# A change to a kernel

A Trainium2 kernel in raw Bass. Each change is traced through the code before it is run; then its result is given, and at the end why.

## The inputs

From the reference program:

~~~python
D_MODEL = 1024
BATCH = 1
SEQ = 256
DEPTH = 1
PLE_DIM = 256
GMLP_WIDTH = 1024
GMLP_GROUPS = 8
GMLP_CHUNK = 128
MOBA_HEADS = 8
MOBA_HEAD_DIM = 128
MOBA_WIDTH = MOBA_HEADS * MOBA_HEAD_DIM
MOBA_BLOCK = 256
MOBA_TOPK = 3
MOBA_QCHUNK = 32
REL_BUCKETS = 32
REL_MAX_DISTANCE = 1024
PEER_HEADS = 8
PEER_N_KEYS = 128
PEER_N_EXPERTS = PEER_N_KEYS * PEER_N_KEYS
PEER_TOPK = 16
PEER_KEY_DIM = 256
PEER_KEY_HALF = PEER_KEY_DIM // 2
PEER_TOK_CHUNK = 128
IN_WIDTHS = (GMLP_WIDTH, GMLP_WIDTH, MOBA_WIDTH, MOBA_WIDTH, MOBA_WIDTH, D_MODEL, D_MODEL)
IN_TOTAL = sum(IN_WIDTHS)
LN_EPS = 1e-5
NEG_INF = -1e30
_first_inputs = first_inputs
_narrow_inputs = first_inputs
DEPTH_2 = 2
N_MIXERS = 3
HEAD_DIM = 64
N_HEADS = D_MODEL // HEAD_DIM
D_FF = 4 * D_MODEL
ROPE_THETA = 10000.0
NORM_EPS = 1e-6
NEG_INF_2 = -1e30
NSA_KV_GROUPS = 4
NSA_CMP_LEN = 32
NSA_CMP_STRIDE = 16
NSA_CMP_HIDDEN = 4 * HEAD_DIM
NSA_SEL_LEN = 64
NSA_TOP_N = 16
NSA_WINDOW = 512
NSA_SEL_QBLOCK = 32
def setup_inputs(seed=0):
    out = dict(first_inputs(seed))
    for name, value in second_inputs(seed + 1).items():
        if name != "x":
            out[name + "_2"] = value
    for name, value in third_inputs(seed + 2).items():
        if name != "x":
            out[name + "_3"] = value
    return out
def setup_inputs(seed=0):
    import zlib
    import numpy as np
    out = dict(_drawn_inputs(seed))
    spreads = {}
    factors = {'norm_g_2': 8.0,
     'nsa_cmp_pos_2': 6.475,
     'fox_b_f_2': 3.433,
     'c_3': 3.462,
     'ada_w_3': 3.309,
     'ada_b_3': 8.0,
     'norm1_w_3': 8.0,
     'norm2_w_3': 8.0,
     'final_norm_w_3': 7.536,
     'm_w_in_3': 7.485,
     'm_i_bias_3': 24.396,
     'm_f_bias_3': 8.0,
     'm_conv_w_3': 8.0,
     'm_conv_b_3': 64.0,
     'm_norm_w_3': 8.0,
     'm_w_out_3': 7.55,
     'h_w_in_3': 6.355,
     'h_norm_w_3': 64.0,
     'h_w_out_3': 6.298,
     'ffn_w_gate_3': 6.019,
     'ffn_w_up_3': 5.619,
     'ffn_w_down_3': 5.657,
     'moe_router_3': 8.0,
     'moe_w_gate_3': 8.0,
     'moe_w_up_3': 7.524,
     'moe_w_down_3': 7.494}
    for name, (base, spread) in spreads.items():
        noise = np.random.default_rng([zlib.crc32(name.encode()), seed]).standard_normal(out[name].shape)
        drawn = base * np.exp(spread * noise) if base else spread * noise
        out[name] = jnp.asarray(drawn.astype(out[name].dtype))
    for name, factor in factors.items():
        out[name] = (out[name] * factor).astype(out[name].dtype)
    return out
~~~

## The kernel

This version passes the check below. Parts that the changes do not touch are left out, as marked.

~~~python
import math
from contextlib import ExitStack, contextmanager
import concourse.bass as bass
import numpy as np
from concourse import mybir
F32 = mybir.dt.float32
F32R = mybir.dt.float32r
BF16 = mybir.dt.bfloat16
U32 = mybir.dt.uint32
ALU = mybir.AluOpType
ACT = mybir.ActivationFunctionType
AX = mybir.AxisListType
P = 128
TOKENS = 256
TT = TOKENS // P
D = 1024
DK = D // P
CHUNK = 4096
RING = 4
# ... lines 20 to 24 left out
TRI = 3 * P
HEADS_A, HEADS_B, HEADS_C = 8, 16, 8
KEYS, TOPK, PEER_HEADS = 128, 16, 8
GROUPS, REP, HD = 4, 4, 64
N_CMP, CMP_LEN, CMP_STRIDE = 15, 32, 16
FFN_TILES, EXPERTS, EXPERT_TILES = 22, 8, 11
EXTRA = 3
SLOTS = EXPERTS + EXTRA
# ... lines 33 to 49 left out
BAND = 32
# ... lines 51 to 76 left out
    def product(w, step=WIDE):
# ... lines 78 to 90 left out
    rows = [_k_major(a["ada_w_3"][layer][:, n:n + WIDE]) for layer in range(2) for n in range(0, 6 * D, WIDE)]
# ... lines 92 to 136 left out
    gate, up, down = (a[n][0] for n in ("moe_w_gate_3", "moe_w_up_3", "moe_w_down_3"))
# ... lines 138 to 148 left out
    bias = np.concatenate([toeplitz[:, :P, :P], toeplitz[:, P:, :]], 2).transpose(1, 0, 2).reshape(P, -1)
# ... lines 150 to 154 left out
    w2k = np.concatenate([w2[0], w2[0]], 2).transpose(1, 0, 2).reshape(P, -1)
# ... lines 156 to 191 left out
def spread(ap, axis, n):
    shape = list(ap.shape)
    return ap.unsqueeze(axis).broadcast_to(shape[:axis] + [n] + shape[axis:])
class Chain:
    def __init__(self, eng, sem):
        self.eng, self.sem, self.n = eng, sem, 0
# ... lines 198 to 202 left out
    def __init__(self, dram, widths, ring, loaded, used, row_used):
        self.dram, self.widths, self.ring, self.loaded, self.used, self.row_used = dram, widths, ring, loaded, used, row_used
        self.rows = []
        self.asked = 0
        self.taken = 0
        self.pending = False
        self.early = []
# ... lines 210 to 246 left out
    def wait(self, eng, c, turn=None):
# ... lines 248 to 254 left out
class Parts:
    SLOTS = 4
    def __init__(self, stream, kinds, hi, lo, high_ready, split, block_used):
        self.stream, self.hi, self.lo = stream, hi, lo
        self.high_ready, self.split, self.block_used = high_ready, split, block_used
        self.blocks = [(stream.taken + n, kind, q) for n, kind in enumerate(kinds) if kind != "." for q in range(4)]
        self.n_high = self.n_low = self.n_used = 0
# ... lines 262 to 287 left out
        c, _, q = self.blocks[b]
# ... lines 289 to 302 left out
def build(nc, d, widths, offsets):
    ctx = ExitStack()
    with ctx:
# ... lines 306 to 309 left out
        def sbuf(name, shape, dt=F32, mem=ctx):
            return mem.enter_context(buffer(name, shape, dt))
# ... lines 312 to 314 left out
        def signals(*names):
            stage[0] += 1
            sems = [nc.alloc_semaphore(f"{n}_{stage[0]}") for n in names]
# ... lines 318 to 321 left out
        ring = sbuf("ring", [P, RING, CHUNK])
# ... lines 323 to 326 left out
        ident = sbuf("ident", [P, P])
        ones = sbuf("ones", [P, TOKENS])
        mask = sbuf("mask", [P, TRI])
# ... lines 330 to 334 left out
        ps = ctx.enter_context(nc.psum_tensor("ps", [P, 8, WIDE], F32))
        loaded = [ctx.enter_context(nc.semaphore(f"chunk_loaded_{i}")) for i in range(RING)]
        quarter_loaded = [ctx.enter_context(nc.semaphore(f"quarter_loaded_{i}")) for i in range(3)]
        used = ctx.enter_context(nc.semaphore("chunk_used"))
        row_used = ctx.enter_context(nc.semaphore("row_used"))
# ... lines 340 to 350 left out
        def product_t(pe, rhs, blocks, at, ready, freed, banks=4):
# ... lines 352 to 458 left out
        def keep_warm(pe, n, bank):
            columns = ones[:].bitcast(BF16)
            for _ in range(n):
                pe.matmul(ps[:, bank, :], columns[:, 0:P], columns, start=True, stop=True, skip_group_check=True)
# ... lines 463 to 527 left out
        def layer_norm(dve, step, y, g, b, out, var_ready, rstd_ready, between=lambda n: None):
# ... lines 529 to 550 left out
            def __init__(self, sems, xhat):
                self.rooted, self.inverted, self.scaled = sems
                self.xhat = xhat
# ... lines 554 to 566 left out
            def __init__(self, gain, x_parts, sems, mem, bias=None, xhat=None, whole=True):
                self.gain, self.parts, self.whole = gain, x_parts, whole
                self.bias = (lambda b: 0.0) if bias is None else bias
                self.direct = not whole or bias is None
                self.inverted, self.scaled, self.turned, self.turned_read, self.act_hi, self.part_hi, self.ready = sems
                self.xhat = sbuf("xhat", [P, D], mem=mem)[:] if xhat is None else xhat[:, 1, :]
                self.order = (0, 2, 4, 6, 1, 3, 5, 7) if self.direct else range(DK)
# ... lines 574 to 643 left out
        def mixers(mem):
# ... lines 645 to 716 left out
            with signals("rel_loaded", "mixed", "mixed_read", "gated") as (rel_loaded, mixed, mixed_read, gated), \
# ... lines 718 to 742 left out
                def _(pool):
                    for g in range(8):
                        pool.wait_ge(mixed_read, g + 1)
                        pool.tensor_tensor(uT[:, g, :], uT[:, g, :], gate[:, g % 2, :], ALU.mult).then_inc(gated, 1)
            rel = p_rel["rel"].rearrange("p (h n) -> p h n", h=HEADS_A)
            scale = float(P) ** -0.5
            def scores(pe, i):
                for a in range(2):
                    h = 2 * i + a
                    pe.matmul(ps[:, a, 0:P], qT[:, h, 0:P], kT[:, h, 0:P], start=True, stop=True)
                    last = pe.matmul(ps[:, a, P:TRI], qT[:, h, P:TOKENS], kT[:, h, :], start=True, stop=True)
                return last
            def logits(dve, i, out):
                return dve.scalar_tensor_tensor(out, ps[:, 0:2, 0:TRI], scale, rel[:, 2 * i:2 * i + 2, :], ALU.mult, ALU.add)
# ... lines 757 to 762 left out
            with signals("g_ready", "g_read", "t_ready", "t_read", "summed", "part_hi", "part_ready", "u_ready",
# ... lines 764 to 767 left out
                    weighed, normed, turned, turned_read, *sems), ExitStack() as own:
# ... lines 769 to 790 left out
                def _(act):
                    for at in range(2 * DK):
                        out, bias = (gaT, "b_ga") if at < DK else (gbT, "b_gb")
# ... lines 794 to 798 left out
                        act.activation(out[:, at % DK, :], ps[:, at % 4, 0:TOKENS], ACT.Sigmoid,
                                       bias=col(bias, at % DK)).then_inc(g_read, 1)
# ... lines 801 to 847 left out
                def _(dve):
                    step = Chain(dve, dve_step)
                    weights.low(dve, 40)
                    def add_to_x(at, t):
                        o = x[:, t, at * WIDE:at * WIDE + WIDE]
                        return dve.scalar_tensor_tensor(o, o, ALPHA, bank_n(at)[:, t, :], ALU.mult, ALU.add,
                                                        accum_out=row_sum[:, t, at:at + 1])
# ... lines 855 to 878 left out
        class HeadsT:
            SIGNALS = ("o_high_ready", "o_ready")
            def __init__(self, parts):
                self.parts = parts
# ... lines 883 to 888 left out
                               ACT.Copy).then_inc(self.high_ready, 1)
            def low(self, dve, b):
                dve.wait_ge(self.high_ready, b + 1)
                o = slice(2 * b, 2 * b + 2)
                dve.tensor_tensor(self.parts[1][:, o, :], ps[:, 4 + b, :].rearrange("p (k n) -> p k n", k=2),
# ... lines 894 to 977 stand in the diff
                    if i:
                        self.keep(act, i - 1)
                    if i == n - 2:
                        act.wait_ge(self.weighted, n // 4)
# ... lines 982 to 985 left out
                act.wait_ge(self.weighted, 3 * n // 4)
                mixer.high(act, 2)
                weights.high(act, 4)
                act.wait_ge(self.weighted, n)
# ... lines 990 to 996 stand in the diff
        def attention(*parts):
            own = Attention(*parts)
            with signals(*Attention.SIGNALS) as sems, ExitStack() as mem:
                own.begin(sems, mem)
                block = mem.enter_context(nc.Block())
                @block.tensor
# ... lines 1003 to 1014 left out
        def feed_forward(kind, tiles, act_func, x_parts, gates=1, starts=True, stops=True, scale_by=None, work=None,
                         normalise=None, ahead=None, rows=None):
# ... lines 1017 to 1027 left out
            with signals("up_ready", "acted", "scaled_ready", "full_ready", "high_ready", "hidden_ready", "down_done",
# ... lines 1029 to 1041 left out
                norm = None if normalise is None else normalise(norm_sems, mem)
# ... lines 1043 to 1057 left out
                def run(eng, step, n, times=1):
                    span = turn * times
                    turns = max((n - head) // span, 0) if rows is None else 0
# ... lines 1061 to 1122 left out
                    def step(j, i=None):
                        up(j + 1, i)
                        down(j, i)
                        if i is None and rows_until(j):
                            sum_rows(rows_until(j))
# ... lines 1128 to 1150 left out
                    def step(j, i=None):
                        if kind == "peer" and j % GROUP == 1 and j > GROUP and j < tiles - KEPT + GROUP:
                            next_gates(j)
                        act.wait_ge(summed, later(j + 1, i))
                        act.activation(act_out[:, j % 2, :], sums[:, j % 2, :] if gates == 1 else sums[:, j % 2, 0, :],
                                       act_func).then_inc(acted, 1)
                        if i is not None or j + 2 < tiles:
                            split_up(j + 2, i)
                        if i is not None or j + 1 < tiles:
                            split_down(j + 1, i)
# ... lines 1161 to 1801 left out
        def post_norm(g, mixer=None, beside=None, attend=None, scratch=None):
            with signals("n_ready", "n_read", "squared", "rooted", "inverted", "y_weighed", "x_ready", "x_squared",
# ... lines 1804 to 1812 left out
                if mixer is not None:
# ... lines 1814 to 1816 left out
                    attend.begin(own_sems[len(mixer.SIGNALS):], own)
# ... lines 1818 to 1826 left out
                if mixer is not None:
# ... lines 1828 to 1839 left out
                    def _(act):
# ... lines 1841 to 1847 left out
                        act.activation(first_half[:], squares[:, :, 0], ACT.Identity, bias=eps_rms[:]).then_inc(squared, 1)
                        for t in range(TT):
# ... lines 1850 to 1852 left out
                            act.activation(y_root[:, t:t + 1], squares[:, t, 1:2], ACT.Sqrt, bias=first_half[:, t:t + 1]).then_inc(rooted, 1)
                            square_x(act, x_ready, junk, t, x_squared, turn.rooted)
                    @block.vector
                    def _(dve):
# ... lines 1857 to 1865 left out
                        dve.tensor_tensor(weighed_y[:, :, 0:WIDE], bank_n(0), spread(g[:, 0:WIDE], 1, TT), ALU.mult).then_inc(y_weighed, 1)
# ... lines 1867 to 1886 left out
                def _(act):
                    for t in range(TT):
# ... lines 1889 to 1892 left out
                        act.activation(y_root[:, t:t + 1], squares[:, t, 0:1], ACT.Sqrt, bias=eps_rms[:]).then_inc(rooted, 1)
# ... lines 1894 to 1911 left out
        def nsa(mem):
            buf, p = params("nsa", mem)
            x_parts = token_parts(mem)
            with ExitStack() as mix:
                n_rope = 14
                qk = sbuf("qk", [P, n_rope, TOKENS], mem=mix)
                v_cmp_t = sbuf("v_cmp_t", [P, 2, TOKENS], mem=mix)
                v_tok = sbuf("v_tok", [P, TT, 2, GROUPS, HD], mem=mix)
                branch = sbuf("branch", [P, TT, 16, 3], mem=mix)
                rot = sbuf("rot", [P, P], mem=mix)
                shift = sbuf("shift", [P, TOKENS], mem=mix)
# ... lines 1923 to 1928 stand in the diff
                with signals("params_loaded", "t_ready", "t_read", "n_ready", "n_read", "pool_step", "rot_made", "rotated", "with_sin",
                             "with_cos", "paired", "pairs_copied", *PARTS, *PreNorm.SIGNALS) as (
                        params_loaded, t_ready, t_read, n_ready, n_read, pool_step, rot_made, rotated, with_sin,
                        with_cos, paired, pairs_copied, *sems), ExitStack() as own:
                    pairs = n_rope // 2
# ... lines 1934 to 1936 left out
                    block = own.enter_context(nc.Block())
# ... lines 1938 to 1943 left out
                    def _(pe):
# ... lines 1945 to 1965 left out
                        for a in range(2):
                            for g in range(GROUPS):
                                half = g % 2
                                lanes = slice(half * HD, half * HD + HD)
# ... lines 1970 to 1998 left out
                    def _(dve):
# ... lines 2000 to 2002 left out
                        def sin(n):
# ... lines 2004 to 2006 left out
                            dve.tensor_tensor(part_sin[:, n % 2], ps[:, 6 + n % 2, :].rearrange("p (b n) -> p b n", b=2),
                                              spread(p["sin"], 1, 2), ALU.mult).then_inc(with_sin, 1)
# ... lines 2009 to 2016 left out
                        dve.tensor_copy(v_tok[:].rearrange("p t a g n -> p t (a g n)"), bank_n(0)).then_inc(n_read, 1)
# ... lines 2018 to 2028 left out
                    def _(pool):
# ... lines 2030 to 2051 left out
                        for n in range(pairs):
                            o = qk[:, 2 * n:2 * n + 2, :]
                            pool.wait_ge(with_sin, n + 1)
                            pool.tensor_tensor(o, o, spread(p["cos"], 1, 2), ALU.mult).then_inc(with_cos, 1)
                            pool.wait_ge(with_cos, 2 * n + 1)
                            pool.tensor_tensor(o, o, part_sin[:, n % 2], ALU.add).then_inc(with_cos, 1)
                hid_nat = sbuf("hid_nat", [GROUPS * N_CMP, 2, 2, P], mem=cmp)
                hid = sbuf("hid", [P, 2, 2, GROUPS, N_CMP], mem=cmp)
                hid_heads = sbuf("hid_heads", [P, 2, 16, N_CMP], mem=cmp)
                k_cmp = sbuf("k_cmp", [P, GROUPS, N_CMP], mem=cmp)
                v_cmp = sbuf("v_cmp", [P, 2, 8, HD], mem=cmp)
                rows = 8 * N_CMP
                w2k = p["w2k"].rearrange("p (a n) -> p a n", a=2)
                w2v = p["w2v"].rearrange("p (a n) -> p a n", a=2)
                prob = sbuf("prob_cmp", [P, TT, 16, N_CMP], mem=cmp)
                prob_t = sbuf("prob_cmp_t", [P, 2, TOKENS], mem=cmp)
                cmp_top = sbuf("cmp_top", [P, TT, 16], mem=cmp)
                n_hid = GROUPS * N_CMP
                def q_of(h, t0, t1):
                    g, r = h // REP, h % REP
# ... lines 2072 to 2080 stand in the diff
                    @block.tensor
                    def _(pe):
                        def turn_hidden(a):
                            pe.wait_ge(hid_done, a + 1)
                            for n in range(2):
                                last = pe.transpose(ps[:, 6, (2 * a + n) * n_hid:(2 * a + n + 1) * n_hid], hid_nat[:, a, n, :],
                                                    ident[0:n_hid, 0:n_hid])
                            last.then_inc(hid_turned, 1)
# ... lines 2089 to 2095 stand in the diff
                            pe.wait_ge(k_kept, 1)
                            for t in range(TT):
                                for b in range(2):
                                    for r in range(REP):
                                        at = (b * REP + r) * N_CMP
                                        for half in range(2):
                                            g = 2 * b + half
# ... lines 2103 to 2166 stand in the diff
                            for g in range(GROUPS):
                                at = g // 2 * REP * N_CMP
                                last = dve.scalar_tensor_tensor(
                                    o[:, g * REP:g * REP + REP, :],
                                    ps[:, t + 2 * (g % 2), at:at + REP * N_CMP].rearrange("p (h c) -> p h c", h=REP), HD ** -0.5,
                                    spread(cmp_mask[:, t, :], 1, REP), ALU.mult, ALU.add)
# ... lines 2173 to 2178 stand in the diff
                            step(dve.tensor_reduce(cmp_top[:, t, :], o, AX.X, ALU.add))
                            step(dve.reciprocal(cmp_top[:, t, :], cmp_top[:, t, :]))
# ... lines 2181 to 2224 stand in the diff
            post_norm(p["post2"])
        def fox(mem, buf_end):
            buf, p = params("fox", mem)
            x_parts = token_parts(mem)
            with ExitStack() as mix:
                qT = sbuf("qT", [P, DK, TOKENS], mem=mix)
                kT = sbuf("kT", [P, DK, TOKENS], mem=mix)
                v = sbuf("v", [P, TT, D], mem=mix)
                decay = sbuf("decay", [P, TT, HEADS_B], mem=mix)
# ... lines 2234 to 2238 left out
                with signals("params_loaded", "t_ready", "t_read", "n_ready", "n_read", "act_step", "dve_step", "summed",
# ... lines 2240 to 2254 left out
                    def _(pe):
# ... lines 2256 to 2266 left out
                        last.then_inc(turned, 1)
# ... lines 2268 to 2288 left out
                    def _(act):
# ... lines 2290 to 2294 left out
                        for at in range(n_t):
                            act.wait_ge(t_ready, at + 1)
                            if at == 4:
                                act.activation(forget[:, 0], ps[0:HEADS_B, 0, 0:TOKENS], ACT.Identity,
                                               bias=col("b_f", rows=HEADS_B)).then_inc(t_read, 1)
# ... lines 2300 to 2302 left out
                            act.activation(out, ps[:, at % 4, 0:TOKENS], ACT.Copy,
                                           scale=HD ** -0.5 if b < DK else 1.0).then_inc(t_read, 1)
                            weights.high(act, b + 5)
                            if at == 7:
                                act.wait_ge(act_step, 1)
                                act.activation(forget[:, 1], forget[:, 1], ACT.Exp, scale=-1.0).then_inc(act_step, 1)
                                act.wait_ge(act_step, 2)
                                act.activation(forget[:, 1], forget[:, 1], ACT.Ln, bias=1.0).then_inc(act_step, 1)
                        weights.high(act, 23)
                        act.wait_ge(turned, 1)
# ... lines 2313 to 2316 left out
                    def _(dve):
# ... lines 2318 to 2332 left out
                        for n in range(pairs):
                            dve.wait_ge(repeated, n + 1)
                            got = ps[:, n % 4, :].rearrange("p (b n) -> p b n", b=2)
# ... lines 2336 to 2350 left out
                def scores(pe, i):
                    for t in range(TT):
                        for a in range(2):
                            lanes = slice(a * HD, a * HD + HD)
                            last = pe.matmul(ps[:, a, t * P:TRI if t else P], qT[lanes, i, t * P:t * P + P], kT[lanes, i, 0:(t + 1) * P],
                                             start=True, stop=True)
                    return last
                def logits(dve, i, out):
                    for a in range(2):
                        h = 2 * i + a
                        for t, o, n in ((0, 0, P), (1, P, TOKENS)):
                            last = dve.scalar_tensor_tensor(out[:, a, o:o + n], ps[:, a, o:o + n], decay[:, t, h:h + 1],
                                                            key_bias[:, h, o:o + n], ALU.add, ALU.add)
                    return last
# ... lines 2365 to 2371 left out
        def add_gated(gate, mixer=None, beside=None):
# ... lines 2373 to 2461 left out
            def __init__(self, layer, gates):
                self.rows = [layer * 12 + piece * 2 + half for piece in (2, 5) for half in range(2)]
                self.gates = [gate[:, half * WIDE:half * WIDE + WIDE] for gate in gates for half in range(2)]
# ... lines 2465 to 2478 left out
            def __init__(self, shifts, gates, gain):
                super().__init__(0, gates)
                self.shifts, self.gain = shifts, gain
# ... lines 2482 to 2509 left out
            def __init__(self, o, gate, first_w, parts):
                self.o, self.gate, self.first_w, self.parts = o, gate, first_w, parts
# ... lines 2512 to 2639 left out
                    def scores(p):
                        for h in (2 * p, 2 * p + 1):
                            half = slice(h % 2 * HD, h % 2 * HD + HD)
                            q, k = qkT[half, h // 2, :], qkT[half, 4 + h // 2, :]
                            pe.matmul(ps[:, h % 2, 0:P], q[:, 0:P], k[:, 0:P], start=True, stop=True)
                            pe.matmul(ps[:, h % 2, P:TRI], q[:, P:TOKENS], k, start=True, stop=True).then_inc(scored, 1)
# ... lines 2646 to 3096 left out
                        def out(t, h):
                            return ps[:, 4 + 2 * t + h // 4, h % 4 * P:h % 4 * P + P]
# ... lines 3099 to 3176 left out
                buf_last = chunk(tiles + 1)[:, 0:max(o + w for o, w in offsets["last"].values())]
# ... lines 3178 to 3276 left out
                    def turn_hidden(g):
                        pe.wait_ge(hid_ready, g + 1)
                        pe.transpose(turned_bank, hid[:, g % 2, :], ident[:]).then_inc(turned, 1)
# ... lines 3280 to 3583 left out
            def gate(n):
                return gates[n][:]
# ... lines 3586 to 3628 left out
~~~

## The check

Each version is built for the chip and then run in the instruction-level simulator with its race detector on. The run must end, and the outputs must be finite and agree with the reference within bounds. A version can fail by a data race, a semaphore race, a deadlock, NaN or inf, wrong values, a read of memory that it has not written, or a refusal by the build. The simulator fills memory that was never written with NaN and refuses most reads of bytes that still belong to an earlier tile.

## Change 1, to the kernel above

~~~diff
--- before.py
+++ after.py
@@ -894,84 +894,129 @@
                                   self.parts[0][:, o, :], ALU.subtract).then_inc(self.ready, 2)
         class Attention:
             SIGNALS = ("scored", "scores_read", "biased", "exped", "probs_ready", "probs_turned", "turned_copied", "weighted", "dve_step")
-            def __init__(self, n, scores, logits, values, out, fresh, gate=None):
+            SOONER = ("sooner_scored", "sooner_read", "sooner_biased", "sooner_exped", "sooner_ready", "sooner_turned", "sooner_copied")
+            def __init__(self, n, scores, logits, values, out, fresh, gate=None, sooner=0):
                 self.n, self.scores, self.logits, self.values, self.out = n, scores, logits, values, out
                 self.fresh, self.gate = fresh, gate
                 self.part = (slice(0, P), slice(P, TRI))
+                self.sooner, self.turned_sooner = sooner, max(sooner - 2, 0)
+                self.ring = max(sooner, 3)
+            def make(self, mem):
+                self.prob = sbuf("prob", [P, self.ring, 2, TRI], mem=mem)
+                self.prob_t = sbuf("prob_t", [P, 2, 2, TRI], mem=mem)
+                self.top = sbuf("top", [P, 2, TT, 2], mem=mem)
+                self.total = sbuf("total", [P, 2, TT, 2], mem=mem)
             def begin(self, sems, mem):
                 (self.scored, self.scores_read, self.biased, self.exped, self.probs_ready, self.probs_turned, self.turned_copied,
                  self.weighted, self.dve_step) = sems
-                self.prob = sbuf("prob", [P, 3, 2, TRI], mem=mem)
-                self.prob_t = sbuf("prob_t", [P, 2, 2, TRI], mem=mem)
-                self.top = sbuf("top", [P, 2, TT, 2], mem=mem)
-                self.total = sbuf("total", [P, 2, TT, 2], mem=mem)
+                if not self.sooner:
+                    self.make(mem)
+            def begin_sooner(self, sems):
+                (self.sooner_scored, self.sooner_read, self.sooner_biased, self.sooner_exped, self.sooner_ready, self.sooner_turned,
+                 self.sooner_copied) = sems
+            def scores_sooner(self, pe, i, banks):
+                if i:
+                    pe.wait_ge(self.sooner_read, i)
+                self.scores(pe, i, banks).then_inc(self.sooner_scored, 1)
+            def logits_sooner(self, dve, i, banks):
+                dve.wait_ge(self.sooner_scored, i + 1)
+                self.logits(dve, i, self.prob[:, i], banks).then_inc(self.sooner_read, 1)
+                dve.wait_ge(self.sooner_read, i + 1)
+                self.peaks(dve, i).then_inc(self.sooner_biased, 1)
+            def exps_sooner(self, act, i):
+                act.wait_ge(self.sooner_biased, i + 1)
+                self.exponents(act, i).then_inc(self.sooner_exped, 1)
+            def normalise_sooner(self, dve, step, i):
+                dve.wait_ge(self.sooner_exped, i + 1)
+                self.normalise(dve, step, i).then_inc(self.sooner_ready, 1)
+            def turn_sooner(self, pe, i):
+                pe.wait_ge(self.sooner_ready, i + 1)
+                if i:
+                    pe.wait_ge(self.sooner_copied, i)
+                self.turns(pe, i).then_inc(self.sooner_turned, 1)
+            def keep_sooner(self, act, i):
+                act.wait_ge(self.sooner_turned, i + 1)
+                act.activation(self.prob_t[:, i % 2], ps[:, 2:4, 0:TRI], ACT.Copy).then_inc(self.sooner_copied, 1)
+            def peaks(self, dve, i):
+                for t in range(TT):
+                    last = dve.tensor_reduce(self.top[:, i % 2, t, :], self.prob[:, i % self.ring, :, self.part[t]], AX.X, ALU.max, negate=True)
+                return last
+            def exponents(self, act, i):
+                for t in range(TT):
+                    for a in range(2):
+                        o = self.prob[:, i % self.ring, a, self.part[t]]
+                        last = act.activation(o, o, ACT.Exp, bias=self.top[:, i % 2, t, a:a + 1],
+                                              accum_out=self.total[:, i % 2, t, a:a + 1])
+                return last
+            def normalise(self, dve, step, j):
+                total, part = self.total, self.part
+                step(dve.reciprocal(total[:, j % 2], total[:, j % 2]))
+                if self.gate is not None:
+                    step(dve.tensor_tensor(total[:, j % 2], total[:, j % 2], self.gate(j), ALU.mult))
+                for t in range(TT):
+                    o = self.prob[:, j % self.ring, :, part[t]]
+                    last = dve.tensor_tensor(o, o, spread(total[:, j % 2, t, :], 2, part[t].stop - part[t].start), ALU.mult)
+                return last
+            def turns(self, pe, j):
+                for a in range(2):
+                    for b in range(3):
+                        last = pe.transpose(ps[:, 2 + a, b * P:b * P + P], self.prob[:, j % self.ring, a, b * P:b * P + P], ident[:])
+                return last
+            def value_products(self, pe, j):
+                for s in range(TT):
+                    for a in range(2):
+                        to = self.out(j, a)
+                        last = pe.matmul(to if s == 0 else to[:, P:TOKENS], self.values(j, a, s),
+                                         self.prob_t[:, j % 2, a, 0:TOKENS] if s == 0 else self.prob_t[:, j % 2, a, TOKENS:TRI],
+                                         start=(s == 0 and self.fresh(j, a)), stop=True, skip_group_check=True)
+                return last
             def products(self, pe, fill=lambda pe, place: None):
-                n, prob, prob_t = self.n, self.prob, self.prob_t
-                for i in range(-1, n + 2):
+                n, sooner, copied = self.n, self.sooner, self.turned_sooner
+                for i in range(sooner - 1, n + 2):
                     if i + 1 < n:
-                        if i >= 0:
-                            pe.wait_ge(self.scores_read, i + 1)
+                        if i >= sooner:
+                            pe.wait_ge(self.scores_read, i + 1 - sooner)
                         self.scores(pe, i + 1).then_inc(self.scored, 1)
                         fill(pe, i + 1)
-                    j = i - 2
-                    if j >= 0:
+                    for j in range(copied) if sooner and i == sooner - 1 else (i - 2,) if i >= 2 else ():
                         if i >= n:
                             fill(pe, i)
-                        pe.wait_ge(self.turned_copied, j + 1)
-                        for s in range(TT):
-                            for a in range(2):
-                                to = self.out(j, a)
-                                last = pe.matmul(to if s == 0 else to[:, P:TOKENS], self.values(j, a, s),
-                                                 prob_t[:, j % 2, a, 0:TOKENS] if s == 0 else prob_t[:, j % 2, a, TOKENS:TRI],
-                                                 start=(s == 0 and self.fresh(j, a)), stop=True, skip_group_check=True)
-                        last.then_inc(self.weighted, 1)
+                        if j >= copied:
+                            pe.wait_ge(self.turned_copied, j + 1 - copied)
+                        self.value_products(pe, j).then_inc(self.weighted, 1)
                     j = i - 1
                     if 0 <= j < n:
-                        pe.wait_ge(self.probs_ready, j + 1)
-                        for a in range(2):
-                            for b in range(3):
-                                last = pe.transpose(ps[:, 2 + a, b * P:b * P + P], prob[:, j % 3, a, b * P:b * P + P], ident[:])
-                        last.then_inc(self.probs_turned, 1)
+                        if j >= sooner:
+                            pe.wait_ge(self.probs_ready, j + 1 - sooner)
+                        self.turns(pe, j).then_inc(self.probs_turned, 1)
             def softmax(self, dve):
-                n, prob, top, total, part = self.n, self.prob, self.top, self.total, self.part
+                n, sooner = self.n, self.sooner
                 step = Chain(dve, self.dve_step)
-                for i in range(n + 1):
+                for i in range(sooner, n + 1):
                     if i < n:
-                        dve.wait_ge(self.scored, i + 1)
-                        if i >= 3:
-                            dve.wait_ge(self.probs_turned, i - 2)
-                        self.logits(dve, i, prob[:, i % 3]).then_inc(self.scores_read, 1)
-                        dve.wait_ge(self.scores_read, i + 1)
-                        for t in range(TT):
-                            last = dve.tensor_reduce(top[:, i % 2, t, :], prob[:, i % 3, :, part[t]], AX.X, ALU.max, negate=True)
-                        last.then_inc(self.biased, 1)
+                        dve.wait_ge(self.scored, i + 1 - sooner)
+                        if i - self.ring >= self.turned_sooner:
+                            dve.wait_ge(self.probs_turned, i - self.ring + 1 - self.turned_sooner)
+                        self.logits(dve, i, self.prob[:, i % self.ring]).then_inc(self.scores_read, 1)
+                        dve.wait_ge(self.scores_read, i + 1 - sooner)
+                        self.peaks(dve, i).then_inc(self.biased, 1)
                     j = i - 1
-                    if j >= 0:
-                        dve.wait_ge(self.exped, j + 1)
-                        step(dve.reciprocal(total[:, j % 2], total[:, j % 2]))
-                        if self.gate is not None:
-                            step(dve.tensor_tensor(total[:, j % 2], total[:, j % 2], self.gate(j), ALU.mult))
-                        for t in range(TT):
-                            o = prob[:, j % 3, :, part[t]]
-                            last = dve.tensor_tensor(o, o, spread(total[:, j % 2, t, :], 2, part[t].stop - part[t].start), ALU.mult)
-                        last.then_inc(self.probs_ready, 1)
+                    if j >= sooner:
+                        dve.wait_ge(self.exped, j + 1 - sooner)
+                        self.normalise(dve, step, j).then_inc(self.probs_ready, 1)
             def exps(self, act, i):
-                act.wait_ge(self.biased, i + 1)
-                for t in range(TT):
-                    for a in range(2):
-                        o = self.prob[:, i % 3, a, self.part[t]]
-                        last = act.activation(o, o, ACT.Exp, bias=self.top[:, i % 2, t, a:a + 1],
-                                              accum_out=self.total[:, i % 2, t, a:a + 1])
-                last.then_inc(self.exped, 1)
+                act.wait_ge(self.biased, i + 1 - self.sooner)
+                self.exponents(act, i).then_inc(self.exped, 1)
             def keep(self, act, j):
-                act.wait_ge(self.probs_turned, j + 1)
+                act.wait_ge(self.probs_turned, j + 1 - self.turned_sooner)
                 if j >= 2:
                     act.wait_ge(self.weighted, j - 1)
                 act.activation(self.prob_t[:, j % 2], ps[:, 2:4, 0:TRI], ACT.Copy).then_inc(self.turned_copied, 1)
             def tail(self, act, mixer, weights):
                 n = self.n
-                for i in range(n):
-                    self.exps(act, i)
+                for i in range(max(self.sooner - 1, 0), n):
+                    if i >= self.sooner:
+                        self.exps(act, i)
                     if i == n - 1:
                         act.wait_ge(self.weighted, n // 2)
                         mixer.high(act, 1)
@@ -990,7 +1035,8 @@
                 mixer.high(act, 3)
             def fill(self, pe, place):
                 if place < 3:
-                    keep_warm(pe, (5, 4, 2)[place], 2)
+                    if not self.sooner:
+                        keep_warm(pe, (5, 4, 2)[place], 2)
                 elif place >= self.n:
                     pe.wait_ge(self.scores_read, self.n)
                     keep_warm(pe, 3 if place == self.n else 6, 0)
@@ -1923,6 +1969,31 @@
                 cmp_mask = sbuf("cmp_mask", [P, TT, N_CMP], mem=mix)
                 cmp_seen = sbuf("cmp_seen", [P, TT], mem=mix)
                 own_head = sbuf("own_head", [P, 8], mem=mix)
+                def of(i):
+                    return i // (2 * REP), i // 2 % REP, i % 2
+                def pair_scores(pe, i, banks=(0, 1)):
+                    pair, r, a = of(i)
+                    for t in range(TT):
+                        for g in range(2):
+                            lanes = slice(g * HD, g * HD + HD)
+                            q, k = qk[lanes, pair * REP + r, :], qk[lanes, 10 + 2 * a + pair, :]
+                            last = pe.matmul(ps[:, banks[g], t * P:TRI if t else P], q[:, t * P:t * P + P], k[:, 0:(t + 1) * P],
+                                             start=True, stop=True)
+                    return last
+                def logits(dve, i, out, banks=(0, 1)):
+                    got = ps[:, banks[0]:banks[1] + 1:banks[1] - banks[0], 0:TRI]
+                    return dve.scalar_tensor_tensor(out, got, HD ** -0.5, spread(mask[:], 1, 2), ALU.mult, ALU.add)
+                def out(i, g):
+                    pair, r, _ = of(i)
+                    block = pair * REP + r
+                    return ps[g * HD:g * HD + HD, 4 + block // 2, block % 2 * TOKENS:block % 2 * TOKENS + TOKENS]
+                def gate(i):
+                    pair, r, a = of(i)
+                    return branch[:].rearrange("p t (g r) a -> p t g r a", g=GROUPS)[:, :, 2 * pair:2 * pair + 2, r, 1 + a]
+                attend = Attention(16, pair_scores, logits, lambda i, g, s: v_tok[:, s, of(i)[2], 2 * of(i)[0] + g, :], out,
+                                   lambda i, g: False, gate, sooner=4)
+                attend.make(mix)
+                sooner_banks = (5, 7)
                 cmp = mix.enter_context(ExitStack())
                 kv_pairs = sbuf("kv_pairs", [P, 2, GROUPS, P], mem=cmp)
                 window = sbuf("window", [P, 2, 16, GROUPS, N_CMP], mem=cmp)
@@ -2072,9 +2143,15 @@
                     half = g % 2 * HD
                     return qk[half:half + HD, (g // 2) * REP + r, t0:t1]
                 with signals("hid_ready", "hid_done", "hid_turned", "hid_copied", "hid_spread", "k_ready", "k_kept", "v_ready", "v_kept",
-                             "scored", "biased", "exped", "probs_ready", "turned", "turned_copied", "dve_step") as (
+                             "scored", "biased", "exped", "probs_ready", "turned", "turned_copied", "dve_step", "gates_ready",
+                             *Attention.SOONER) as (
                         hid_ready, hid_done, hid_turned, hid_copied, hid_spread, k_ready, k_kept, v_ready, v_kept,
-                        scored, biased, exped, probs_ready, turned, turned_copied, dve_step), nc.Block() as block:
+                        scored, biased, exped, probs_ready, turned, turned_copied, dve_step, gates_ready,
+                        *sooner_sems), nc.Block() as block:
+                    attend.begin_sooner(sooner_sems)
+                    hid_banks = [ps[0:n_hid, 4, a * TOKENS:(a + 1) * TOKENS] for a in range(2)]
+                    key_bank = ps[:, 6, 4 * n_hid:5 * n_hid]
+                    value_banks = [ps[0:rows, 6, 5 * n_hid + b * HD:5 * n_hid + b * HD + HD] for b in range(2)]
                     @block.sync
                     def _(sp):
                         stream.feed(sp, 2)
@@ -2089,7 +2166,7 @@
                         def keys():
                             pe.wait_ge(hid_copied, 1)
                             for n in range(2):
-                                last = pe.matmul(ps[:, 7, 0:n_hid], w2k[:, n, :], hid[:, 0, n].rearrange("p g c -> p (g c)"),
+                                last = pe.matmul(key_bank, w2k[:, n, :], hid[:, 0, n].rearrange("p g c -> p (g c)"),
                                                  start=(n == 0), stop=(n == 1))
                             last.then_inc(k_ready, 1)
                         def scores():
@@ -2103,64 +2180,81 @@
                                             last = pe.matmul(ps[:, t + 2 * half, at:at + N_CMP], q_of(g * REP + r, t * P, t * P + P),
                                                              k_cmp[half * HD:half * HD + HD, g, :], start=True, stop=True)
                                 last.then_inc(scored, 1)
-                        between = {2: lambda: turn_hidden(0), 4: keys, 6: scores}
+                        between = {6: lambda: turn_hidden(0), 8: keys, 10: scores}
+                        sooner_at = {(0, 0): 0, (0, 6): 1, (0, 12): 2, (1, 2): 3}
                         for a in range(2):
                             c = stream.take(pe)
                             w = stream.slot(c)
                             for k in range(16):
                                 if a == 1 and k in between:
                                     between[k]()
-                                last = pe.matmul(ps[0:n_hid, 4 + a, 0:TOKENS], window[:, a, k].rearrange("p g c -> p (g c)"),
+                                if (a, k) in sooner_at:
+                                    attend.scores_sooner(pe, sooner_at[a, k], sooner_banks)
+                                last = pe.matmul(hid_banks[a], window[:, a, k].rearrange("p g c -> p (g c)"),
                                                  w[:, k * 256:k * 256 + 256], start=(k == 0), stop=(k == 15))
                                 if k == 0:
                                     stream.release(last)
                             last.then_inc(hid_ready, 1)
                             stream.pending = True
+                        turn_hidden(1)
                         for t in range(TT):
                             pe.wait_ge(probs_ready, t + 1)
                             for b in range(2):
                                 last = pe.transpose(ps[0:rows, 2 + t, b * P:b * P + P],
                                                     prob[:, t, 8 * b:8 * b + 8, :].rearrange("p h c -> p (h c)"), ident[:])
                             last.then_inc(turned, 1)
-                        turn_hidden(1)
                         pe.wait_ge(hid_spread, 1)
                         for b in range(2):
                             for n in range(2):
-                                last = pe.matmul(ps[0:rows, 7, b * HD:b * HD + HD],
+                                last = pe.matmul(value_banks[b],
                                                  hid_heads[:, n, 8 * b:8 * b + 8, :].rearrange("p h c -> p (h c)"), w2v[:, n, :],
                                                  start=(n == 0), stop=(n == 1))
                         last.then_inc(v_ready, 1)
-                        keep_warm(pe, 7, 0)
+                        pe.wait_ge(turned_copied, TT)
+                        attend.turn_sooner(pe, 0)
+                        keep_warm(pe, 4, 0)
                         pe.wait_ge(v_kept, 1)
-                        pe.wait_ge(turned_copied, TT)
+                        pe.wait_ge(attend.sooner_read, attend.sooner)
                         for b in range(2):
                             for r in range(REP):
                                 heads = v_cmp[0:rows, b, 2 * r:2 * r + 2, :].rearrange("p g n -> p (g n)")
                                 pe.matmul(ps[:, 4 + 2 * b + r // 2, r % 2 * TOKENS:r % 2 * TOKENS + TOKENS], heads,
                                           prob_t[0:rows, b], start=(r % 2 == 0), stop=False, skip_group_check=True)
+                        attend.turn_sooner(pe, 1)
                     @block.scalar
                     def _(act):
                         def hidden(a):
                             act.wait_ge(hid_ready, a + 1)
-                            act.activation(hid_nat[:, a], ps[0:n_hid, 4 + a, 0:TOKENS].rearrange("p (n m) -> p n m", n=2),
+                            act.activation(hid_nat[:, a], hid_banks[a].rearrange("p (n m) -> p n m", n=2),
                                            ACT.Silu).then_inc(hid_done, 1)
                         def copy_hidden(a):
                             act.wait_ge(hid_turned, a + 1)
                             act.activation(hid[:, a], ps[:, 6, 2 * a * n_hid:2 * (a + 1) * n_hid].rearrange("p (n g c) -> p n g c", n=2, g=GROUPS),
                                            ACT.Copy).then_inc(hid_copied, 1)
-                        act.activation(branch[:], branch[:], ACT.Sigmoid)
+                        act.activation(branch[:], branch[:], ACT.Sigmoid).then_inc(gates_ready, 1)
+                        for i in range(3):
+                            attend.exps_sooner(act, i)
                         hidden(0)
                         copy_hidden(0)
                         act.wait_ge(k_ready, 1)
-                        act.activation(k_cmp[:], ps[:, 7, 0:n_hid].rearrange("p (g c) -> p g c", g=GROUPS), ACT.Copy).then_inc(k_kept, 1)
+                        act.activation(k_cmp[:], key_bank.rearrange("p (g c) -> p g c", g=GROUPS), ACT.Copy).then_inc(k_kept, 1)
+                        attend.exps_sooner(act, 3)
                         for t in range(TT):
                             act.wait_ge(biased, t + 1)
                             act.activation(prob[:, t], prob[:, t], ACT.Exp).then_inc(exped, 1)
                         hidden(1)
                         copy_hidden(1)
+                        for i in range(2):
+                            attend.keep_sooner(act, i)
                     @block.vector
                     def _(dve):
                         step = Chain(dve, dve_step)
+                        for i in range(attend.sooner):
+                            attend.logits_sooner(dve, i, sooner_banks)
+                            if i == 1:
+                                dve.wait_ge(gates_ready, 1)
+                            if i:
+                                attend.normalise_sooner(dve, step, i - 1)
                         for t in range(TT):
                             o = prob[:, t]
                             dve.wait_ge(scored, t + 1)
@@ -2173,6 +2267,8 @@
                             step(last)
                             step(dve.tensor_reduce(cmp_top[:, t, :], o, AX.X, ALU.max))
                             dve.tensor_tensor(o, o, spread(cmp_top[:, t, :], 2, N_CMP), ALU.subtract).then_inc(biased, 1)
+                            if t == 0:
+                                attend.normalise_sooner(dve, step, attend.sooner - 1)
                         for t in range(TT):
                             o = prob[:, t]
                             dve.wait_ge(exped, t + 1)
@@ -2181,44 +2277,22 @@
                             step(dve.scalar_tensor_tensor(cmp_top[:, t, :], cmp_top[:, t, :], cmp_seen[:, t:t + 1], branch[:, t, :, 0],
                                                           ALU.mult, ALU.mult))
                             dve.tensor_tensor(o, o, spread(cmp_top[:, t, :], 2, N_CMP), ALU.mult).then_inc(probs_ready, 1)
-                        for t in range(TT):
-                            dve.wait_ge(turned, t + 1)
-                            dve.tensor_copy(prob_t[0:rows, :, t * P:t * P + P],
-                                            ps[0:rows, 2 + t, 0:2 * P].rearrange("p (b n) -> p b n", b=2)).then_inc(turned_copied, 1)
                         dve.wait_ge(hid_copied, 2)
                         for n in range(2):
                             last = dve.tensor_copy(hid_heads[:, n].rearrange("p (g r) c -> p g r c", g=GROUPS),
                                                    spread(hid[:, 1, n], 2, REP))
                         last.then_inc(hid_spread, 1)
+                        for t in range(TT):
+                            dve.wait_ge(turned, t + 1)
+                            dve.tensor_copy(prob_t[0:rows, :, t * P:t * P + P],
+                                            ps[0:rows, 2 + t, 0:2 * P].rearrange("p (b n) -> p b n", b=2)).then_inc(turned_copied, 1)
                         dve.wait_ge(v_ready, 1)
                         for b in range(2):
                             last = dve.tensor_tensor(v_cmp[0:rows, b].rearrange("p (r g) n -> p g r n", g=2),
-                                                     spread(spread(ps[0:rows, 7, b * HD:b * HD + HD], 1, REP), 1, 2),
+                                                     spread(spread(value_banks[b], 1, REP), 1, 2),
                                                      spread(own_head[0:rows, :].rearrange("p (g r) -> p g r", g=2), 3, HD), ALU.mult)
                         last.then_inc(v_kept, 1)
                 cmp.close()
-                def of(i):
-                    return i // (2 * REP), i // 2 % REP, i % 2
-                def scores(pe, i):
-                    pair, r, a = of(i)
-                    for t in range(TT):
-                        for g in range(2):
-                            lanes = slice(g * HD, g * HD + HD)
-                            q, k = qk[lanes, pair * REP + r, :], qk[lanes, 10 + 2 * a + pair, :]
-                            last = pe.matmul(ps[:, g, t * P:TRI if t else P], q[:, t * P:t * P + P], k[:, 0:(t + 1) * P],
-                                             start=True, stop=True)
-                    return last
-                def logits(dve, i, out):
-                    return dve.scalar_tensor_tensor(out, ps[:, 0:2, 0:TRI], HD ** -0.5, spread(mask[:], 1, 2), ALU.mult, ALU.add)
-                def out(i, g):
-                    pair, r, _ = of(i)
-                    block = pair * REP + r
-                    return ps[g * HD:g * HD + HD, 4 + block // 2, block % 2 * TOKENS:block % 2 * TOKENS + TOKENS]
-                def gate(i):
-                    pair, r, a = of(i)
-                    return branch[:].rearrange("p t (g r) a -> p t g r a", g=GROUPS)[:, :, 2 * pair:2 * pair + 2, r, 1 + a]
-                attend = Attention(16, scores, logits, lambda i, g, s: v_tok[:, s, of(i)[2], 2 * of(i)[0] + g, :], out,
-                                   lambda i, g: False, gate)
                 post_norm(p["post1"], mixer=HeadsT(x_parts), attend=attend)
             feed_forward("relu2", MLP_TILES, ACT.Relu, x_parts,
                          normalise=lambda *place: PreNorm(lambda b: col("norm_g", DK + b), x_parts, *place, whole=False))
~~~

### Trace

1. The diff in order:
 - `Attention` gains `sooner`, `ring`, `make`, `begin_sooner` and the `*_sooner` methods. `prob` goes from 3 to `max(sooner, 3)` slots.
 - `products`, `softmax`, `exps`, `keep` and `tail` start later, with shifted counts.
 - `fill` skips the first warm-up when `sooner` is set.
 - In `nsa`, `attend` is built early with `sooner=4`; `attend.make(mix)` allocates early; `sooner_banks = (5, 7)`.
 - In the compression block the hidden products move to two halves of bank 4, keys and values to bank 6, and early scores, exps, turns and keeps are interleaved.
 - `gates_ready` is new. The DVE copies of `prob_t` move after `hid_spread`. The old definitions after `cmp.close()` go.

2. Early score loop. Does PE overwrite banks 5 and 7 before DVE reads them? `scores_sooner` waits `sooner_read >= i`, and `logits_sooner` increments it once per trip. For i=3 PE waits for 3, reached after logits 2. The two `g` lanes lie on different row halves and write banks 5 and 7 separately. The later write into banks 4 to 7 waits `attend.sooner_read` at 4. This closes.

3. `prob`, `top` and `total` early. Slots are `prob[:, 0..3]`. `top` and `total` have two slots, so trip 2 reuses slot 0. On DVE, `normalise_sooner(0)` runs at i=1 after `sooner_exped >= 1`, so exp 0 has read `top[0]` before peaks 2 write it. Exp 2 waits `sooner_biased >= 3`, raised after that normalise on DVE. For i=3, slot 1 was released by `normalise_sooner(1)` at i=2. The branch gates are read first by `normalise(0)`, behind `gates_ready >= 1`. Each small dependent step goes through `Chain`. This closes.

4. Waits inside the compression block. PE at (1,6) turns hidden 0 after `hid_done >= 1`; ACT reaches `hidden(0)` after exps 0 to 2, whose scores PE issued at (0,0), (0,6) and (0,12). Keys at k=8 wait `hid_copied`; scores at k=10 wait `k_kept`. ACT's `exps_sooner(3)` needs scores 3, issued at (1,2). DVE's `normalise_sooner(3)` follows `biased` 1, and ACT supplies exp 3 before waiting for that `biased`. No cycle here.

5. Banks 6, 2 and 3. Bank 6 holds columns 0 to 240 for turned hidden, 240 to 300 for keys, and 300 to 428 for values (n_hid is 60), inside 512. Keys wait `hid_copied` 1; hidden 1 is turned after `hid_done` 2, after ACT copied keys; values wait `hid_spread`, after hidden 1 is copied. `turn_sooner(0)` into banks 2 and 3 waits `turned_copied >= 2`. `turn_sooner(1)` waits `sooner_copied >= 1`. These accesses are ordered.

6. Bank 4. `hid_banks` puts a=0 at columns 0 to 256 and a=1 at 256 to 512. ACT's `hidden(0)` reads the first half after `hid_ready >= 1`. PE begins a=1 with k=0 to 5, and only k=6 waits `hid_done`. The bytes are disjoint, and the a=1 start clears bits, not a=0's data. However, the Trainium skill's PSUM page says a TensorE write and a ScalarE read of one bank and quadrant collide even at disjoint columns. Nothing printed orders these against each other, so this is a possible overlap in time, dependent on when ACT finishes exps 0 to 2.

7. Main loop start. `products` starts at i=3: scores 4, value products for j=0 and 1 (their `prob_t` copies come from the earlier block), then turns 2 without a `probs_ready` wait, since j < 4. At i=4 it waits `scores_read >= 1` before scores 5; at j=2 it waits `turned_copied >= 1`. `tail` starts at i=3 and calls `keep(2)`: `probs_turned >= 1` and `weighted >= 1`, both supplied at i=3. This closes.

8. Slot reuse. For i=4 and 5, `i - ring` is 0 and 1, below `turned_sooner` 2, and those slots were turned earlier. For i=6 the wait is `probs_turned >= 1`, which is turn 2, the owner of slot 2. For i=15 it is 15-4+1-2=10, meaning turn 11, the owner of slot 3. This matches.

9. Totals at the end. `softmax` increments `scores_read` for i=4 to 15, that is 12 times. `scores_sooner` and `logits_sooner` use `sooner_read`, another semaphore. `products` at i=14 waits 14+1-4=11 before scores 15. Which other waiter uses the old total? `fill` still has `elif place >= self.n:` then `pe.wait_ge(self.scores_read, self.n)`. With n=16 the wait is for 16, and the only printed increment stops at 12.

10. Is that branch reached? In `products`, at i=16 with j=14, `if i >= n: fill(pe, i)` runs before the value products. If the callback is `attend.fill`, PE stops there. The call site in `post_norm` is in left-out lines; yet the change edits `fill` for `self.sooner`, which only this `nsa` instance sets, so the method is meant to serve it.

11. Consequences. PE halts before `weighted` reaches 15. ACT's `tail` then waits for ever in `keep(n - 1)`: it needs `probs_turned >= 14`, and PE, halted before turns 15, has raised it to 13. DVE has finished all 12 increments and has no further logits. Nothing printed can supply the missing four.

12. Weighing. The count of 12 against 16 is certain on every schedule once `fill` is passed. The bank 4 sharing is earlier in the program but depends on an overlap and touches disjoint bytes, so it ranks second. The forecast is a hang on TensorE in the `nsa` attention, at the first `fill` past the last score, with a bank 4 conflict as the alternative.

Verdict before the run: it deadlocks (chance of passing: 6 in 100).

### Result

The version failed with a data race.

~~~text
PsumBankConflict: PSUM bank conflict (core 0): Activation READ(ps) and the earlier PE WRITE(ps) both use PSUM bank 4, partitions 0-31, and nothing orders them: the earlier instruction is PE instruction #7345 and engine Activation is only synchronized with PE instructions through #7335.
Prior Instruction I-13736 :  PE Matmult out=[dt.float32@ps_set+2304:[[4096, 60], [1, 256]]] in=[dt.float32@ring_set+9472:[[16384, 128], [1, 256]], dt.float32@window_set+1260:[[1920, 128], [1, 60]]] start_tensor_calc=False stop_tensor_calc=False tile_size=(128, 64) tile_position=(0, 0) 
Current Instruction I-13849 : ACT Activation wait:S[hid_ready_13]>=1 out=[dt.float32@hid_nat_set:[[512, 60], [1, 256]]] in=[dt.float32@ps_set+2048:[[4096, 60], [1, 256]], 0, 1, 0] func=ActivationFunctionType.Silu  update:S[hid_done_13]++1
~~~

## Trying a fix

Step 6 found it: the earlier write, PE #7345, is an `a=1` hidden product into bank 4 (`ps_set+2304`); the ACT Silu reads `ps_set+2048`, ordered only through #7335. The halves need separate banks. Step 9's count of 16 against 12 in `fill` is mended too.

~~~diff
--- before.py
+++ after.py
@@ -1039,5 +1039,5 @@
                         keep_warm(pe, (5, 4, 2)[place], 2)
                 elif place >= self.n:
-                    pe.wait_ge(self.scores_read, self.n)
+                    pe.wait_ge(self.scores_read, self.n - self.sooner)
                     keep_warm(pe, 3 if place == self.n else 6, 0)
         def attention(*parts):
@@ -2150,5 +2150,5 @@
                         *sooner_sems), nc.Block() as block:
                     attend.begin_sooner(sooner_sems)
-                    hid_banks = [ps[0:n_hid, 4, a * TOKENS:(a + 1) * TOKENS] for a in range(2)]
+                    hid_banks = [ps[0:n_hid, 4 * a, 0:TOKENS] for a in range(2)]
                     key_bank = ps[:, 6, 4 * n_hid:5 * n_hid]
                     value_banks = [ps[0:rows, 6, 5 * n_hid + b * HD:5 * n_hid + b * HD + HD] for b in range(2)]
~~~

Bank 0 is idle until `scores()`, which PE reaches only after `turn_hidden(0)` has waited for `hid_done`, so the first Silu has finished reading. The second product keeps bank 4, whose next writer follows `v_kept`. `fill` now waits for 12, the number of late logits, and is unchanged where `sooner` is 0. The remaining risk is a shifted count in the left-out lines of `post_norm` or `tail`. Chance of passing: 85 in 100.

The patched version passed the check.

The run confirms that the two edits together pass the check; the patched version was not run on a chip. Moving the `a=0` product to bank 0 cures the fault: no wait is added, and PE may still run ahead of the first Silu. Separate banks were not the only cure: a PE wait for `hid_done` before the `a=1` products would have ordered the pair too. Of what the change set out to do it gives up only the sharing of bank 4. The `fill` hunk was not tested alone, and whether `attend.fill` is the callback rests on left-out lines.

## Why change 1 failed

The deciding rule, in the Trainium skill's PSUM page, is bank and quadrant, not bytes: two engines that touch one bank and quadrant need an order. Before the change `4 + a` gave each hidden product its own bank, so PE could start a=1 while ACT read a=0.

For the second fault, a wait must count only what its own semaphore receives. `scores_read` now counts the late logits alone; the early ones raise `sooner_read`.

On a chip, overlapping accesses would be harmed too: the page measures a TensorE write against a ScalarE read at disjoint columns as `PSUM_COLLISION`. Whether they overlap here is not run; likely only on some timings.

The trace in hindsight. Step 6 found the pair and then discounted it: "this is a possible overlap in time, dependent on when ACT finishes exps 0 to 2". Step 12 ranked it second, as it "depends on an overlap and touches disjoint bytes". A checker of order needs no real overlap: the first wait tying PE's a=1 matmuls to ACT's read is at k=6, so the unordered pair exists on every schedule. It also stands in the compression block, before the attention that steps 9 to 11 examine.

The second fault of steps 9 to 11 agrees with the code: 12 increments (i=4 to 15) against a wait for 16. The hang itself was not shown, since the race stopped the run first, and no run kept the old wait with the bank fault gone. The counts in steps 7 and 8 also hold.

To carry over. When a change packs PSUM regions into one bank, check that any two accesses by different engines to one bank and quadrant are ordered, reads against reads included, even with disjoint columns. Rank an unordered pair ahead of a later hang.
